# A change to a kernel

A Trainium2 kernel in raw Bass. Each change is traced through the code before it is run; then its result is given, and at the end why.

## The inputs

From the reference program:

~~~python
D_MODEL = 1024
BATCH = 1
SEQ = 256
DEPTH = 2
A_HEAD_DIM = 64
A_HEADS = D_MODEL // A_HEAD_DIM
DILATED_PAIRS = ((128, 1), (512, 4), (2048, 16))
DBLK = 128
MLA_HEADS = D_MODEL // 64
Q_RANK = 3 * D_MODEL // 8
KV_RANK = D_MODEL // 4
NOPE_DIM = 64
ROPE_DIM = 32
QK_DIM = NOPE_DIM + ROPE_DIM
V_DIM = 64
QBLK = 128
ROPE_THETA = 10000.0
N_EXPERTS = 64
N_GROUPS = 8
TOPK_GROUPS = 4
TOP_K = 6
EXPERT_DIM = D_MODEL // 4
SHARED_DIM = D_MODEL // 4
ROUTED_SCALE = 2.5
EXPERT_BLOCK = 256
NORM_EPS = 1e-6
kernel_name = 'yoco_dilated_mla_moe_adaln_block'
_drawn_inputs = setup_inputs
def setup_inputs(seed: int = 0) -> dict:
    key = jax.random.key(seed)
    ks = jax.random.split(key, 40)
    ctr = [0]
    def nxt():
        ctr[0] += 1
        return ks[ctr[0] - 1]
    f32 = jnp.float32
    D = D_MODEL
    n_a, n_b = _layer_split()
    def w(shape, fan_in, scale=1.0):
        return jax.random.normal(nxt(), shape, f32) * (scale * fan_in ** -0.5)
    def gain(shape):
        return 1.0 + 0.05 * jax.random.normal(nxt(), shape, f32)
    def small(shape, s):
        return s * jax.random.normal(nxt(), shape, f32)
    x = jax.random.normal(nxt(), (BATCH, SEQ, D), f32)
    c = jax.random.normal(nxt(), (BATCH, D), f32)
    pos = (jnp.arange(SEQ, dtype=jnp.int32)[None, :]
           + jax.random.randint(nxt(), (BATCH, 1), 0, 64, dtype=jnp.int32))
    return {
        'x': x, 'c': c, 'pos': pos,
        'ada_w': w((DEPTH, D, 6 * D), D, 0.5),
        'ada_b': small((DEPTH, 6 * D), 0.05),
        'norm1_g': gain((DEPTH, D)),
        'norm2_g': gain((DEPTH, D)),
        'a_w_qkv': w((n_a, D, 3 * A_HEADS * A_HEAD_DIM), D),
        'a_q_norm': gain((n_a, A_HEAD_DIM)),
        'a_k_norm': gain((n_a, A_HEAD_DIM)),
        'a_w_o': w((n_a, A_HEADS * A_HEAD_DIM, D), A_HEADS * A_HEAD_DIM),
        'kv_ada_w': w((D, 2 * D), D, 0.5),
        'kv_ada_b': small((2 * D,), 0.05),
        'kv_norm_g': gain((D,)),
        'kv_w_down': w((D, KV_RANK + ROPE_DIM), D),
        'kv_latent_norm': gain((KV_RANK,)),
        'kv_w_uk': w((KV_RANK, MLA_HEADS * NOPE_DIM), KV_RANK),
        'kv_w_uv': w((KV_RANK, MLA_HEADS * V_DIM), KV_RANK),
        'kv_k_norm': gain((QK_DIM,)),
        'b_w_dq': w((n_b, D, Q_RANK), D),
        'b_q_latent_norm': gain((n_b, Q_RANK)),
        'b_w_uq': w((n_b, Q_RANK, MLA_HEADS * QK_DIM), Q_RANK),
        'b_q_norm': gain((n_b, QK_DIM)),
        'b_w_o': w((n_b, MLA_HEADS * V_DIM, D), MLA_HEADS * V_DIM),
        'moe_w_router': w((DEPTH, D, N_EXPERTS), D),
        'moe_router_bias': small((DEPTH, N_EXPERTS), 0.01),
        'moe_w_gate_up': w((DEPTH, N_EXPERTS, D, 2 * EXPERT_DIM), D),
        'moe_w_down': w((DEPTH, N_EXPERTS, EXPERT_DIM, D), EXPERT_DIM),
        'moe_shared_gate_up': w((DEPTH, D, 2 * SHARED_DIM), D),
        'moe_shared_down': w((DEPTH, SHARED_DIM, D), SHARED_DIM),
    }
def setup_inputs(seed=0):
    import zlib
    import numpy as np
    out = dict(_drawn_inputs(seed))
    spreads = {}
    factors = {'kv_norm_g': 4.284,
     'kv_latent_norm': 3.358,
     'kv_k_norm': 5.584,
     'b_q_latent_norm': 4.97,
     'b_q_norm': 7.57}
    for name, (base, spread) in spreads.items():
        noise = np.random.default_rng([zlib.crc32(name.encode()), seed]).standard_normal(out[name].shape)
        drawn = base * np.exp(spread * noise) if base else spread * noise
        out[name] = __import__('jax').numpy.asarray(drawn.astype(out[name].dtype))
    for name, factor in factors.items():
        out[name] = (out[name] * factor).astype(out[name].dtype)
    return out
~~~

## The kernel

This version passes the check below. Parts that the changes do not touch are left out, as marked.

~~~python
import itertools
from contextlib import ExitStack
import numpy as np
import concourse.bass as bass
from concourse import mybir
P = 128
F32 = mybir.dt.float32
F32R = mybir.dt.float32r
I32 = mybir.dt.int32
ALU = mybir.AluOpType
ACT = mybir.ActivationFunctionType
AX_X = mybir.AxisListType.X
# ... lines 13 to 15 left out
KT = D // P
# ... lines 17 to 32 left out
ADA = 4 * 512
FIXED = 4
# ... lines 35 to 52 left out
def plan_passes():
# ... lines 54 to 56 left out
    for kind in "qqpqpqpqpxqpqpqpqpqp":
        if kind == "q":
            add_pass(*[(next(narrow), 32) for _ in range(4)])
        elif kind == "p":
            add_pass(*[(next(wide), 64) for _ in range(2)])
# ... lines 62 to 70 left out
def slots_in_turn(p):
    first = positions(p + 1)[0]
    turn = [4] + [(first + i) % 4 for i in range(4)]
    return [j % 4 if j < first else turn[(j - first) % 5] for j in range(E)]
# ... lines 75 to 79 left out
for _name, _n in (("ident", P), ("ones", P), ("quarters", 4), ("strips", 1), ("eps", 1), ("halfpi", 1),
# ... lines 81 to 94 left out
def constants():
# ... lines 96 to 102 left out
    put("ones", 1.0)
# ... lines 104 to 108 left out
    first = lambda e: E - 1 - e + 32768 * np.maximum(FIXED - e, 0)
    put("bonus_row", first(np.arange(E))[None, :])
    put("bonus_col", np.where(q < E, first(q), 0))
# ... lines 112 to 120 left out
def build(nc: bass.Bass, t: dict, out: bass.AP):
    with ExitStack() as ctx:
        sems = {}
        def sem(name):
            if name not in sems:
                sems[name] = ctx.enter_context(nc.semaphore(name))
            return sems[name]
        def sb(name, shape, dt=F32, scope=ctx):
            return scope.enter_context(nc.sbuf_tensor(name, shape, dt))
        bank = [ctx.enter_context(nc.psum_tensor(f"bank{i}", [P, 512], F32)) for i in range(8)]
# ... lines 131 to 146 left out
        csilu = sb("csilu", [P, KT])
# ... lines 148 to 151 left out
        small = sb("small", [P, 64])
        eps_c = cst[:, CO["eps"][0]:CO["eps"][1]]
        def const(name, rows=P):
            return cst[0:rows, CO[name][0]:CO[name][1]]
# ... lines 156 to 160 left out
        with ExitStack() as att:
# ... lines 162 to 172 left out
            with ExitStack() as first:
                qkn = sb("qkn", [P, 4, NT * N], scope=first)
                sq = sb("sq", [P, 2, NT * N], scope=first)
                ssq = sb("ssq", [P, 8, 8], scope=first)
                srt = sb("srt", [P, 8, 8], scope=first)
                srs = sb("srs", [P, 8, 8], scope=first)
            with ExitStack() as heads:
# ... lines 180 to 182 left out
                acc = sb("acc", [P, ADA], scope=heads)
# ... lines 184 to 266 left out
                    loads_b.append((rows_b[r:r + 1, rep * n:rep * n + n], src))
            return loads_a, loads_b
        ROWS_A, ROWS_B = rows_loads()
        chunks = []
        def chunk(name, src, k, n):
            chunks.append((name, src, k, n))
        def by_rows(w):
            return w.rearrange("(k p) n -> p k n", p=P)
        def ada_chunks(g, k0, k1):
            for k in range(k0, k1):
                src, j = (t["ada_w"][g // 3], g % 3) if g < 6 else (t["kv_ada_w"], 0)
                chunk(("ada", g, k), src.rearrange("(p k) n -> p k n", k=KT)[:, k:k + 1, j * ADA:(j + 1) * ADA], 1, ADA)
# ... lines 279 to 286 stand in the diff
            ada_chunks(g, 0, KT)
        for l in range(2):
            if l == 1:
                ada_chunks(4, 0, KT)
                kvd = by_rows(t["kv_w_down"])
                chunk(("kvd", 1, 0), kvd[:, :, 0:KVR], KT, KVR)
                chunk(("kvd", 1, 1), kvd[:, :, KVR:KVR + ROPE], KT, ROPE)
                dq = by_rows(t["b_w_dq"][0])
                chunk(("dq", 1, 0), dq[:, :, 0:256], KT, 256)
                chunk(("dq", 1, 1), dq[:, :, 256:QR], KT, QR - 256)
                chunk(("uk", 1, 0), by_rows(t["kv_w_uk"]), 2, D)
# ... lines 298 to 300 left out
            wo = by_rows(t["a_w_o"][0] if l == 0 else t["b_w_o"][0])
            for j in range(4):
                ada_chunks(ADA_IN_WO[l], 2 * j, 2 * j + 2)
                chunk(("wo", l, j), wo[:, :, j * 256:(j + 1) * 256], KT, 256)
# ... lines 305 to 307 left out
        number = {c[0]: i for i, c in enumerate(chunks)}
# ... lines 309 to 311 left out
        for l in range(2):
            a = ring_of(number[("sgu", l, 0)])
# ... lines 314 to 321 left out
        def slot(name):
            i = number[name]
# ... lines 324 to 346 left out
        def _(sp):
            def load_chunks(names):
                for name in names:
                    i = number[name]
                    _, src, k, n = chunks[i]
                    if i >= RING:
                        sp.wait_ge(sem("chunk_used"), i - RING + 1)
# ... lines 354 to 360 left out
            def gu_load(l, j, e, half):
# ... lines 362 to 364 left out
                elif GU_SLOT[j] == 4:
                    sp.wait_ge(sem("chunk_used"), number[("sgu", l, 1)] + 1)
# ... lines 367 to 392 left out
            cut = [number[("sgu", 0, 1)] + 1, len(order)]
            done = 0
            for l in range(2):
                if l == 0:
# ... lines 397 to 426 left out
                    done = number[("ada", 3, 0)]
                    load_chunks(order[9:done])
                    sp.wait_ge(sem("qkv_ps"), 12)
                else:
# ... lines 431 to 433 left out
                    load_chunks(order[done:number[("uq", 1, 0)]])
                    done = number[("uq", 1, 0)]
# ... lines 436 to 448 left out
                sp.wait_ge(sem("ada_sums"), SUMS_TURN[ADA_IN_WO[l]])
                pass_loads(l, 1)
                sp.wait_ge(sem("order"), l + 1)
                for p in range(2, NP):
                    pass_loads(l, p)
                    if p == SHARED_DOWN:
                        sp.wait_ge(sem("chunk_used"), number[("sgu", l, 1)] + 1)
# ... lines 456 to 468 left out
                if l == 0:
                    ahead = order[done:done + RING]
                    load_chunks([c for c in ahead if ring_of(number[c]) not in xg_rings])
                    sp.wait_ge(sem("routed"), 1)
                    load_chunks([c for c in ahead if ring_of(number[c]) in xg_rings])
# ... lines 474 to 478 left out
        def _(pe):
            def use(name):
                i = number[name]
                pe.wait_ge(sem(f"chunk_in{ring_of(i)}"), 16 * (i // RING + 1))
                return slot(name)
            def used(ins):
                ins.then_inc(sem("chunk_used"), 1)
            def mm(o, a, b, first, last):
                return nc.tensor.matmul(o, a, b, start=first, stop=last)
            def tr(o, a, rows=P):
                return nc.tensor.transpose(o, a, const("ident")[0:rows, 0:rows])
            def norm_transposes(n):
# ... lines 491 to 493 left out
                        for ti in range(NT):
                            k = 2 * j + kk
                            last = tr(bank[j][:, kk * N + ti * P:kk * N + (ti + 1) * P], xn[:, ti, k * P:(k + 1) * P])
                    last.then_inc(sem("xT_ps"), 1)
                if n == 3:
                    gate_half(3, 0)
                    gate_half(3, 1, 6)
                pe.wait_ge(sem("hT_dve"), 2 * n + 4)
                pe.wait_ge(sem("hT_act"), 2 * n)
            def ada_columns(g):
                pe.wait_ge(sem("row_sb"), ADA_TURN[g] + 1)
# ... lines 505 to 532 stand in the diff
            def attention(l, q_of, k_of):
                heads, pairs = H * l, H // 2 * l
                def scores(g):
                    if g >= 2:
                        pe.wait_ge(sem("s_ready"), heads + 2 * g - 2)
                    for c0, c1, kn in ((0, P, P), (P, SC, N)):
                        for h in (2 * g, 2 * g + 1):
                            last = mm(bank[h % 4][:, c0:c1], q_of(h)[:, c0:c0 + P], k_of(h)[:, 0:kn], True, True)
                    last.then_inc(sem("s_ps"), 1)
                def p_transposes(h):
                    pe.wait_ge(sem("p_norm"), heads + h + 1)
                    if h >= 2:
                        pe.wait_ge(sem("pT_sb"), heads + h - 1)
                    for c in range(3):
                        last = tr(bank[4 + h % 2][:, c * P:(c + 1) * P], p_sb[:, h % 4, c * P:(c + 1) * P])
                    last.then_inc(sem("pT_ps"), 1)
                def values(g):
                    pe.wait_ge(sem("pT_sb"), heads + 2 * g + 2)
                    if g >= 1:
                        pe.wait_ge(sem("o_sb"), pairs + g)
                    for q, c, ti in ((0, 0, 0), (1, 1, 0), (1, 2, 1)):
                        for u, h in enumerate((2 * g, 2 * g + 1)):
                            last = mm(bank[6][u * HD:(u + 1) * HD, q * P:(q + 1) * P], v_sb[:, ti, h * HD:(h + 1) * HD],
                                      pT_sb[:, h % 4, c * P:(c + 1) * P], c < 2, c != 1)
                    last.then_inc(sem("o_ps"), 1)
# ... lines 558 to 572 stand in the diff
                    if g >= 3:
                        values(g - 3)
                pe.wait_ge(sem("o_sb"), pairs + H // 2)
# ... lines 576 to 584 stand in the diff
                ada_sums(ADA_IN_WO[l])
                ada_columns(ADA_IN_WO[l])
            def experts(l):
                pe.wait_ge(sem("router_in"), 16 * 5)
                for ti in range(NT):
                    for k in range(KT):
                        last = mm(bank[4][:, ti * E:(ti + 1) * E], hT[:, k, ti * P:(ti + 1) * P], w_router[:, l, k, :],
                                  k == 0, k == KT - 1)
                last.then_inc(sem("logits"), 1)
                for j in range(4):
                    ti, half = j // 2, j % 2
                    for k in range(4):
                        last = tr(bank[j][:, k * P:(k + 1) * P], hT[:, 4 * half + k, ti * P:(ti + 1) * P])
                    last.then_inc(sem("h_ps"), 1)
                def shared_gate_up(j, f, b):
                    w = use(("sgu", l, j))
                    for k in range(KT):
                        last = mm(bank[b][:, f * N:(f + 1) * N], w[:, k, f * P:(f + 1) * P], hT[:, k, :], k == 0, k == KT - 1)
                    if f == FE // P - 1:
                        used(last)
                pe.wait_ge(sem("gate_sb"), 6 * l + 2)
# ... lines 606 to 608 left out
                mm(bank[4][:, 0:E], const("tri"), chosen[:, 0, :], True, True)
                mm(bank[4][:, E:2 * E], const("ones"), chosen[:, 0, :], True, False)
                mm(bank[4][:, E:2 * E], const("tri"), chosen[:, 1, :], False, True).then_inc(sem("ranks"), 1)
                for ti in range(NT):
                    mm(bank[5][0:E, 0:E], const("ones")[:, 0:E], chosen[:, ti, :], ti == 0, ti == NT - 1)
                for ti in range(NT):
                    last = mm(bank[5][0:E, E:E + 1], chosen[:, ti, :], const("ones")[:, 0:1], ti == 0, ti == NT - 1)
                last.then_inc(sem("counts"), 1)
                shared_gate_up(0, 1, 6)
                def gather_half(i, half, banks=(4, 7)):
                    pe.wait_ge(sem(f"sel_ready{l}"), i + 1)
                    for kk in range(4):
                        o = bank[banks[kk // 2]][:, (kk % 2) * N:(kk % 2 + 1) * N]
                        for ti in range(NT):
                            for h in (h_hi, h_lo):
                                last = mm(o, h[:, ti, 4 * half + kk, :], sel[:, ti, :], ti == 0 and h is h_hi,
                                          ti == NT - 1 and h is h_lo)
                    last.then_inc(sem(f"gath_done{l}"), 1)
                def gather_pair(p):
                    pe.wait_ge(sem(f"sel_ready{l}"), p - (NP - NP // 2 - 1))
                    for k in range(KT):
                        o = bank[4 if k < 4 else 7][:, (k % 4) * P:(k % 4 + 1) * P]
                        for ti in range(NT):
                            for h in (h_hi, h_lo):
                                last = mm(o, h[:, ti, k, :], sel[:, ti, 0:P], ti == 0 and h is h_hi, ti == NT - 1 and h is h_lo)
                    last.then_inc(sem(f"gath_done{l}"), 1)
                def gate_up(p):
# ... lines 636 to 640 left out
                    for half in range(2):
                        for j in positions(p):
                            pe.wait_ge(sem(f"gu_in{GU_SLOT[j]}{half}"), 16 * loads(GU_SLOT, l, j))
                        for k in range(half * KT // 2, (half + 1) * KT // 2):
                            for c0, w, j, _ in PASSES[p]:
                                c = P * (p % 2) + c0
                                last = mm(bank[GU_BANK[p]][c0:c0 + w, :], xg[l][p // 2 % 2][:, k, c:c + w],
                                          gu_slot[l][GU_SLOT[j]][:, k, :], k == 0, k == KT - 1)
                        last.then_inc(sem(f"gu_done{l}"), 1)
                def scatter(count, first=False, stop=False):
                    pe.wait_ge(sem(f"y_act{l}"), 2 * count)
                    pe.wait_ge(sem(f"y_dve{l}"), count)
                    for ti in range(NT):
                        for half in range(2):
                            for y in (y_hi, y_lo):
                                last = nc.tensor.matmul(bank[2 * ti + half][:, :], st[:, ti * P:(ti + 1) * P],
                                                        y[:, half * 512:(half + 1) * 512], start=first and y is y_hi,
# ... lines 658 to 669 left out
                def down(p):
# ... lines 671 to 673 left out
                    for half in range(2):
                        if half == 1 and p < NP - 2:
                            pe.wait_ge(sem(f"xg_ready{l}"), p + 3)
                        for f in range(2):
                            for c0, w, j, _ in PASSES[p]:
                                last = mm(bank[6 + half][c0:c0 + w, :], hhT[:, f, c0:c0 + w],
# ... lines 680 to 703 left out
                mm(bank[5][0:1, 128:128 + E], const("row")[0:E, :], hot[:, :], True, True).then_inc(sem("order_ps"), 1)
                mm(bank[1][0:E, 128:131], const("tri")[0:E, 0:E], flag[:, 0:3], True, False)
                mm(bank[1][0:E, 129:131], const("ones")[0:E, 0:E], flag[:, 0:2], False, False)
                mm(bank[1][0:E, 130:131], const("ones")[0:E, 0:E], flag[:, 0:1], False, True)
                mm(bank[1][0:1, 132:133], flag[:, 3:4], const("ones")[0:E, 0:1], True, True).then_inc(sem("places"), 1)
                pe.wait_ge(sem("tabT"), l + 1)
                for r in range(2):
                    for ti in range(NT):
                        last = mm(bank[0][:, (2 * r + ti) * E:(2 * r + ti + 1) * E], rtT[:, r, ti * P:(ti + 1) * P], hot[:, :],
# ... lines 713 to 717 left out
                for ti in range(NT):
                    o = bank[1][:, 256 + ti * OVER:256 + (ti + 1) * OVER]
                    mm(o, rtT[:, 0, ti * P:(ti + 1) * P], onehot[:, 4, :], True, False)
                    mm(o, const("ones")[0:E, :], onehot[:, 3, :], False, True)
                for ti in range(NT):
                    mm(bank[1][:, 384 + ti * OVER:384 + (ti + 1) * OVER], rtT[:, 1, ti * P:(ti + 1) * P], onehot[:, 4, :],
                       True, True)
                mm(bank[1][0:1, 192:192 + OVER], const("row")[0:E, :], onehot[:, 4, :], True, True).then_inc(sem("over_ps"), 1)
# ... lines 726 to 729 left out
                for p in range(1, NP):
# ... lines 731 to 739 left out
                    scatter(p, first=p == 1)
# ... lines 741 to 750 left out
                with pe.If(trips > NP):
                    with pe.Fori(NP, trips) as p:
# ... lines 753 to 757 left out
                        for k in range(KT):
                            for u in range(2):
                                last = mm(bank[5][u * C:(u + 1) * C, :], xg[l][0][:, k, u * C:(u + 1) * C],
# ... lines 761 to 765 left out
                        for half in range(2):
                            for f in range(2):
                                for u in range(2):
                                    last = mm(bank[6 + half][u * C:(u + 1) * C, :], hhT[:, f, u * C:(u + 1) * C],
# ... lines 770 to 780 left out
            def block_sums(j):
                if j:
                    pe.wait_ge(sem("mod_sb"), j)
                for s in range(2):
                    pe.wait_ge(sem(f"ada_0_in{j}{s}"), 16)
                    for k in range(2):
                        for q in range(4):
                            last = nc.tensor.matmul(bank[7][32 * q:32 * q + 1, s * N:(s + 1) * N], csilu[:, 2 * q + k:2 * q + k + 1],
# ... lines 789 to 791 left out
            def block_columns(j):
                pe.wait_ge(sem("row_sb"), j + 1)
                for m in range(4):
                    last = mm(bank[7][:, m:m + 1], ada_row[:, m * P:(m + 1) * P], const("strips"), True, True)
# ... lines 796 to 809 left out
            pe.wait_ge(sem("const_in"), 16)
            pe.wait_ge(sem("rows_in"), 16 * len(ROWS_A))
            tr(bank[0][:, 0:P], rows_a[:, :]).then_inc(sem("vcol_ps"), 1)
            pe.wait_ge(sem("csilu"), 1)
# ... lines 814 to 830 left out
            nc.tensor.transpose(bank[5][:, 0:NROWS_B], rows_b[0:NROWS_B, :], const("ident")[0:NROWS_B, 0:NROWS_B])\
# ... lines 832 to 838 left out
                        last = tr(bank[4 + c % 2][:, b2 * N + ti * P:b2 * N + (ti + 1) * P],
                                  qkn[:, c % 4, ti * N + b2 * P:ti * N + (b2 + 1) * P])
                last.then_inc(sem("qkT_ps"), 1)
            for c in range(4, 12):
                if c % 2 == 0:
                    pe.wait_ge(sem(f"qkv_in{c // 2}"), 16)
                w = qkv_w[c // 2 % 3][:, :, c % 2 * 256:c % 2 * 256 + 256]
                if c >= 5:
                    pe.wait_ge(sem("qkv_sb"), c - 4)
                for ti in range(NT):
                    for k in range(KT):
# ... lines 850 to 865 stand in the diff
            pair = lambda tt: (lambda h: tt[HD * (h % 2):HD * (h % 2) + HD, h // 2, :])
            attention(0, pair(qT), pair(kT))
            norm_transposes(1)
            experts(0)
            ada_steps(4, 0, KT)
            norm_transposes(2)
            ada_columns(4)
            for i, (name, b, n) in enumerate(((("kvd", 1, 0), 4, KVR), (("kvd", 1, 1), 5, ROPE), (("dq", 1, 0), 6, 256),
                                              (("dq", 1, 1), 7, QR - 256))):
                w = use(name)
                if b == 7:
                    pe.wait_ge(sem("mod_sb"), ADA_TURN[4] + 1)
                src = hkvT if name[0] == "kvd" else hT
                for ti in range(NT):
                    for k in range(KT):
                        last = mm(bank[b][:, ti * n:(ti + 1) * n], src[:, k, ti * P:(ti + 1) * P], w[:, k, :],
# ... lines 882 to 888 left out
            def up(name, src, kn, n, banks):
                w = use(name)
                for ti in range(NT):
                    for half, b in enumerate(banks[ti]):
                        for k in range(kn):
                            last = mm(bank[b][:, 0:n], src[:, k, ti * P:(ti + 1) * P], w[:, k, half * n:(half + 1) * n],
# ... lines 895 to 935 left out
        def _(act):
            A = ["act", 0, act]
            def after(name):
                act.wait_ge(sem("chunk_used"), number[name] + 1)
# ... lines 940 to 946 left out
            act.wait_ge(sem("c_in"), 16)
            nc.scalar.activation(csilu[:, :], c_col[:, :], ACT.Silu).then_inc(sem("csilu"), 1)
            def norm_root(n):
                if n == 0:
                    act.wait_ge(sem("x_in"), 16)
                    act.wait_ge(sem("const_in"), 16)
                else:
                    act.wait_ge(sem("x_new"), n)
                squares = junk[:, :] if n else hT[:, 0:D // N, :].rearrange("p k n -> p (k n)")
                for ti in range(NT):
                    link(A, nc.scalar.activation(squares, x[:, ti, :], ACT.Square, accum_out=small[:, ti:ti + 1]))
# ... lines 958 to 963 stand in the diff
                if g in (4, 6):
                    after(("ada", g, KT - 1))
                copy(row_of[g][:, :], bank[7][:, :]).then_inc(sem("row_sb"), 1)
            def norm(n, outs):
                norm_root(n)
                if n == 2:
                    ada_rows(4)
                act.wait_ge(sem("amp"), AMP_TURN[n])
                for j in (1, 3):
                    act.wait_ge(sem("xT_ps"), 4 * n + j + 1)
                    for a, s0, dst in outs:
                        for kk in range(2):
                            k = 2 * j + kk
                            last = nc.scalar.activation(dst[:, k, :], bank[j][:, kk * N:(kk + 1) * N], ACT.Identity,
                                                        bias=mod[:, s0 + k:s0 + k + 1], scale=amp[:, a, k:k + 1])
                    last.then_inc(sem("hT_act"), 1)
# ... lines 980 to 986 stand in the diff
                            act.wait_ge(sem("s_ready"), heads + h + 1)
                            if h >= 4:
                                act.wait_ge(sem("pT_ps"), heads + h - 3)
                            for ti, (c0, c1) in enumerate(((0, P), (P, SC))):
                                last = nc.scalar.activation(p_sb[:, h % 4, c0:c1], s_sb[:, h % 4, c0:c1], ACT.Exp,
                                                            bias=nmax[:, h, ti:ti + 1], accum_out=lsum[:, h, ti:ti + 1])
                            last.then_inc(sem("p_ready"), 1)
                    if 2 <= g < H // 2 + 2:
                        if g >= 4:
                            act.wait_ge(sem("o_ps"), pairs + g - 3)
                        for h in (2 * g - 4, 2 * g - 3):
                            act.wait_ge(sem("pT_ps"), heads + h + 1)
                            copy(pT_sb[:, h % 4, :], bank[4 + h % 2][:, 0:SC]).then_inc(sem("pT_sb"), 1)
# ... lines 1000 to 1005 stand in the diff
                nc.scalar.activation(score[:, :, :].rearrange("p t e -> p (t e)"), bank[4][:, 0:NT * E], ACT.Sigmoid)\
                    .then_inc(sem("score"), 1)
                for j in range(4):
                    act.wait_ge(sem("h_ps"), 4 * l + j + 1)
                    copy(interleaved(h_hi, j), in_order(bank[j])).then_inc(sem("h_act"), 1)
                def gathered(i, half, banks=(4, 7)):
                    act.wait_ge(sem(f"gath_done{l}"), 2 * i + half + 1)
                    for b in (1, 0):
                        k = 4 * half + 2 * b
                        last = copy(xg[l][i % 2][:, k:k + 2, :].rearrange("p k c -> p (k c)"), bank[banks[b]][:, :])
                    last.then_inc(sem(f"xg_ready{l}"), 1)
# ... lines 1017 to 1038 left out
                    y_high(p)
                act.wait_ge(sem("table"), l + 1)
                trips = act.value_load(tab_i[0:1, ITEMS:ITEMS + 1], min_val=NP, max_val=NP + OVER // 2)
                with act.If(trips > NP):
                    with act.Fori(NP, trips) as p:
                        act.wait_ge(sem(f"gath_done{l}"), p + 1)
                        for b, k in ((7, 4), (4, 0)):
                            last = copy(xg[l][0][:, k:k + 4, 0:P], bank[b][:, :].rearrange("p (k c) -> p k c", c=P))
                        last.then_inc(sem(f"xg_ready{l}"), 1)
                        silu(p, 5)
                        y_high(p)
            for j in range(4):
# ... lines 1051 to 1058 stand in the diff
                        act.wait_ge(sem("ssq"), c - 1)
                    nc.scalar.activation(sq[:, c % 2, :], bank[QKV_BANK[c % 5]][:, :], ACT.Square).then_inc(sem("sq"), 1)
                    act.wait_ge(sem("ssq"), c + 1)
                    nc.scalar.activation(srt[:, c, :], ssq[:, c, :], ACT.Sqrt, bias=eps_c, scale=1.0 / HD)\
                        .then_inc(sem("srt"), 1)
                if c >= 4:
                    b = c - 4
                    act.wait_ge(sem("qkT_ps"), b + 1)
                    src = bank[4 + b % 2][:, :]
                    if b < 4:
                        copy(qT[:, 2 * b:2 * b + 2, :].rearrange("p k n -> p (k n)"), src, scale=qk_gain[:, 0:1])\
# ... lines 1070 to 1075 stand in the diff
            act.wait_ge(sem("angles"), 1)
            for a in range(2):
                last = nc.scalar.activation(ang[:, 4 + a, :, :], ang[:, 2 + a, :, :], ACT.Sin)
            last.then_inc(sem("sines"), 1)
            norm(2, ((2, 48, hT), (4, 96, hkvT)))
            act.wait_ge(sem("lat_raw"), 1)
            for ti in range(NT):
                nc.scalar.activation(junk[:, 512 + ti * ROPE:512 + (ti + 1) * ROPE], kpe[:, ti, :], ACT.Square, accum_out=small[:, 12 + ti:13 + ti])
                link(A, nc.scalar.activation(junk[:, 0:KVR], lat_kv[:, ti, :], ACT.Square, accum_out=small[:, 8 + ti:9 + ti]))
            nc.scalar.activation(small[:, 14:16], small[:, 8:10], ACT.Sqrt, bias=eps_c, scale=1.0 / KVR)\
                .then_inc(sem("lat_rt"), 1)
            act.wait_ge(sem("lat_raw"), 2)
            for ti in range(NT):
                link(A, nc.scalar.activation(junk[:, 0:QR], lat_q[:, ti, :], ACT.Square, accum_out=small[:, 10 + ti:11 + ti]))
            nc.scalar.activation(small[:, 16:18], small[:, 10:12], ACT.Sqrt, bias=eps_c, scale=1.0 / QR)\
# ... lines 1091 to 1109 left out
            def qk_root(n):
                act.wait_ge(sem("qk_ss"), n + 1)
                r = slice(0, 32) if n == 0 else slice(8 * n - 8, 8 * n)
                nc.scalar.activation(hs_row(3 if n == 0 else 2)[:, r], hs_row(1 if n == 0 else 0)[:, r], ACT.Sqrt, bias=eps_c,
# ... lines 1114 to 1128 left out
            for g in range(8):
                act.wait_ge(sem("mT_ps"), 2 * g + 1)
                copy(qT[0:QK, 2 * g:2 * g + 2, :].rearrange("p k n -> p (k n)"), bank[g % 2][0:QK, :], scale=qk_gain[0:QK, 1:2])\
                    .then_inc(sem("mT_act"), 1)
            attention(1)
            norm(3, ((3, 72, hT),))
            experts(1)
        @block.vector
        def _(dve):
            V = ["dve", 0, dve]
            v = nc.vector
            def after(name):
                dve.wait_ge(sem("chunk_used"), number[name] + 1)
            def flat(a):
                return a.rearrange("p a b -> p (a b)")
            v.memset(bank[7][:, :], 0.0).then_inc(sem("bank_zero"), 1)
            def modulation(g, a=None, s0=None, gain=None):
                bias = col("kv_ada_b", 0, 16) if g == 6 else col("ada_b", 16 * g, 16)
                dve.wait_ge(sem("ada_ps"), ADA_TURN[g] + 1)
                v.tensor_tensor(mod[:, 16 * g:16 * g + 16], bank[7][:, 0:16], bias, ALU.add).then_inc(sem("mod_sb"), 1)
                dve.wait_ge(sem("mod_sb"), ADA_TURN[g] + 1)
                if a is not None:
                    v.scalar_tensor_tensor(out=amp[:, a, :], in0=mod[:, s0:s0 + 8], scalar=1.0, in1=gain, op0=ALU.add,
                                           op1=ALU.mult).then_inc(sem("amp"), 1)
            def gate_half(n, half, b=7):
                dve.wait_ge(sem("gate_in"), 32 * (n // 2 + 1))
                dve.wait_ge(sem("gate_ps"), 2 * n + half + 1)
                gh = gate[:, n % 2, half * 512:(half + 1) * 512]
                v.tensor_tensor(gh, bank[b][:, :], gh, ALU.add).then_inc(sem("gate_sb"), 1)
            def ada_step(g, k):
                i = number[("ada", g, k)]
                if k == 0 and g != 1:
                    dve.wait_ge(sem("ada_sums"), SUMS_TURN[g] - 1)
                dve.wait_ge(sem(f"chunk_in{ring_of(i)}"), 16 * (i // RING + 1))
                w = slot(("ada", g, k))[:, 0, :]
                if k == 0:
                    ins = v.tensor_scalar(acc[:, :], w, csilu[:, 0:1], None, ALU.mult)
                else:
                    ins = v.scalar_tensor_tensor(out=acc[:, :], in0=w, scalar=csilu[:, k:k + 1], in1=acc[:, :], op0=ALU.mult,
                                                 op1=ALU.add)
                ins.then_inc(sem("chunk_used"), 1)
                dve.wait_ge(sem("chunk_used"), i + 1)
            def norm_scale(n):
                dve.wait_ge(sem("x_rt"), n + 1)
                link(V, v.reciprocal(small[:, 4:6], small[:, 2:4]))
                for ti in range(NT):
                    v.tensor_scalar(xn[:, ti, :], x[:, ti, :], small[:, 4 + ti:5 + ti], None, ALU.mult)\
# ... lines 1176 to 1179 left out
                    modulation(3, 2, 56, col("norm1_g", 8, 8))
                if n == 3:
                    modulation(5, 3, 80, col("norm2_g", 8, 8))
                dve.wait_ge(sem("amp"), AMP_TURN[n])
                for j in (0, 2):
                    dve.wait_ge(sem("xT_ps"), 4 * n + j + 1)
                    for a, s0, dst in outs:
                        for kk in range(2):
                            k = 2 * j + kk
                            last = v.tensor_scalar(dst[:, k, :], bank[j][:, kk * N:(kk + 1) * N], amp[:, a, k:k + 1],
                                                   mod[:, s0 + k:s0 + k + 1], ALU.mult, ALU.add)
                    last.then_inc(sem("hT_dve"), 1)
# ... lines 1192 to 1202 stand in the diff
                        dve.wait_ge(sem("s_ps"), pairs + g + 1)
                        if g >= 2:
                            dve.wait_ge(sem("p_ready"), heads + 2 * g - 2)
                        if l == 0:
                            for h in both:
                                slope = float(np.exp2(np.float32(-8.0 * (h + 1) / H)))
                                last = v.scalar_tensor_tensor(out=s_sb[:, h % 4, :], in0=negrel[:, :], scalar=slope,
                                                              in1=bank[h % 4][:, 0:SC], op0=ALU.mult, op1=ALU.add)
                            link(V, last)
                        for h in both:
                            src, mask = (s_sb[:, h % 4, :], const("logcount")) if l == 0 else (bank[h % 4], const("causal"))
                            for ti, (c0, c1) in enumerate(((0, P), (P, SC))):
# ... lines 1215 to 1229 left out
                dve.wait_ge(sem("gate_sb"), 4 * l + 2)
                for c in range(4):
                    for k in (2 * c, 2 * c + 1):
                        ada_step(ADA_IN_WO[l], k)
                    after(("wo", l, c))
# ... lines 1235 to 1241 left out
            def experts(l):
# ... lines 1243 to 1293 left out
                def slots_from_1(n, w):
                    return const("slot1")[:, 0:w].unsqueeze(1).unsqueeze(1).broadcast_to([P, NT, n, w])
# ... lines 1296 to 1309 left out
                v.scalar_tensor_tensor(out=keys[:, 0, :], in0=bank[5][0:E, 0:E], scalar=float(E), in1=const("bonus_row", E),
                                       op0=ALU.mult, op1=ALU.add)
                v.tensor_copy(count[:, 0:1], bank[5][0:E, E:E + 1])
                link(V, v.scalar_tensor_tensor(out=count[:, 1:2], in0=bank[5][0:E, E:E + 1], scalar=float(E),
                                               in1=const("bonus_col", E), op0=ALU.mult, op1=ALU.add))
                link(V, v.tensor_scalar(keys[:, 1, :], keys[:, 0, :], count[:, 1:2], None, ALU.is_gt))
                link(V, v.tensor_reduce(rank[:, 0:1], keys[:, 1, :], AX_X, ALU.add))
                v.tensor_scalar(hot[:, :], const("rank_of", E), rank[:, 0:1], None, ALU.is_equal)
# ... lines 1318 to 1338 left out
                for c in range(3):
                    last = v.tensor_scalar(onehot[:, c, :], const("iota", E), place[:, c:c + 1], flag[:, c:c + 1],
# ... lines 1341 to 1410 left out
                dve.wait_ge(sem("gate_sb"), 4 * l + 4)
# ... lines 1412 to 1434 left out
                    k = 2 * j + kk
                    last = v.tensor_scalar(hT[:, k, :], bank[XT_BANK[j]][:, kk * N:(kk + 1) * N], amp[:, 0, k:k + 1], mod[:, k:k + 1],
                                           ALU.mult, ALU.add)
                last.then_inc(sem("hT_dve"), 1)
            dve.wait_ge(sem("vcol_ps"), 2)
            link(V, v.tensor_copy(vcol[:, P:NROWS], bank[5][:, 0:NROWS_B]))
            link(V, v.memset(qk_gain[:, 1:2], QK ** -0.5))
            link(V, v.tensor_tensor(qk_gain[:, 0:1], col("a_q_norm"), col("a_k_norm"), ALU.mult))
            link(V, v.tensor_scalar(qk_gain[:, 0:1], qk_gain[:, 0:1], HD ** -0.5, None, ALU.mult))
            link(V, v.scalar_tensor_tensor(out=qk_gain[0:HD, 1:2], in0=col("b_q_norm", rows=HD), scalar=QK ** -0.5,
                                           in1=col("kv_k_norm", rows=HD), op0=ALU.mult, op1=ALU.mult))
# ... lines 1446 to 1460 stand in the diff
                    link(V, v.tensor_copy(pos_qf[:, :], pos_q[:, :]))
                    v.tensor_scalar(negrel[:, 0:P], pos_kf[:, 0:P], pos_qf[:, 0:1], None, ALU.subtract)
                    link(V, v.tensor_scalar(negrel[:, P:SC], pos_kf[:, :], pos_qf[:, 1:2], None, ALU.subtract))
                if c < 8:
# ... lines 1465 to 1471 stand in the diff
                        dve.wait_ge(sem("qkT_ps"), c - 3)
                    v.tensor_tensor(qkn[:, c % 4, :].rearrange("p (g d) -> p g d", d=HD),
                                    bank[QKV_BANK[c % 5]][:, :].rearrange("p (g d) -> p g d", d=HD),
                                    srs[:, c, :].unsqueeze(2).broadcast_to([P, 8, HD]), ALU.mult).then_inc(sem("qkv_sb"), 1)
                else:
                    dve.wait_ge(sem("qkv_ps"), c + 1)
                    v.tensor_copy(v_sb[:, :, (c - 8) * N:(c - 7) * N], bank[QKV_BANK[c % 5]][:, :].rearrange("p (t n) -> p t n", t=NT))\
                        .then_inc(sem("qkv_sb"), 1)
                for g, k in turns:
                    ada_step(g, k)
            attention(0)
            norm(1, ((1, 24, hT),))
            experts(0)
            for ti in range(NT):
                link(V, v.tensor_scalar(ang[:, 0, ti, :], const("inv"), pos_qf[:, ti:ti + 1], None, ALU.mult))
# ... lines 1487 to 1505 left out
            for n, (lat, s0) in enumerate(((lat_kv, 14), (lat_q, 16))):
                dve.wait_ge(sem("lat_rt"), n + 1)
                link(V, v.reciprocal(small[:, s0 + 4:s0 + 6], small[:, s0:s0 + 2]))
                for ti in range(NT):
                    last = v.tensor_scalar(lat[:, ti, :], lat[:, ti, :], small[:, s0 + 4 + ti:s0 + 5 + ti], None, ALU.mult)
# ... lines 1511 to 1533 left out
            v.tensor_tensor(hs_rs[:, 1, :, :], hs_rs[:, 1, :, :], small[:, 12:14].unsqueeze(2).broadcast_to([P, NT, H]), ALU.add)\
# ... lines 1535 to 1576 left out
            gate_half(3, 0)
            gate_half(3, 1, 6)
# ... lines 1579 to 1599 left out
~~~

## The check

Each version is built for the chip and then run in the instruction-level simulator with its race detector on. The run must end, and the outputs must be finite and agree with the reference within bounds. A version can fail by a data race, a semaphore race, a deadlock, NaN or inf, wrong values, a read of memory that it has not written, or a refusal by the build. The simulator fills memory that was never written with NaN and refuses most reads of bytes that still belong to an earlier tile. The race detector takes semaphore waits and drains, with what follows from them, as order. Queue order serves between TensorE's matmuls and transposes, except in the row-tile case below; on another engine it does not order a compute instruction's write after an earlier compute instruction's read, whatever the distance. It also counts as data races, when nothing orders them, two engines on one PSUM bank and 32-partition quadrant, reads included; two matmuls from different row tiles of one tiling mode into one bank and quadrant; and two Pool instructions in which different Q7 cores both read or both write the same 16 partitions, the cores being counted from each operand's start partition. A wait on an engine's compute instruction covers its earlier compute instructions. Most reads of SBUF or PSUM bytes last written under another tensor's name are refused, padding included.

## Change 1, to the kernel above

~~~diff
--- before.py
+++ after.py
@@ -279,8 +279,7 @@
         ADA_IN_WO = (3, 5)
         ADA_TURN = {1: 4, 2: 5, 6: 6, 3: 7, 4: 8, 5: 9}
         AMP_TURN = {1: 5, 2: 7, 3: 8}
-        SUMS_TURN = {1: 1, 2: 2, 6: 3, 3: 4, 5: 5}
-        BY_SUMS = {1: KT, 2: KT, 6: 4, 3: KT, 5: KT}
+        SUMS_TURN = {1: 1, 2: 2, 3: 3, 5: 4}
         GATES_BY = {1: 0, 2: 2, 6: 4, 3: 4, 4: 4, 5: 6}
         GATE_GROUP = (1, 2, 4, 5)
         for g in (1, 2, 6):
@@ -505,28 +504,28 @@
                 for m in range(4):
                     last = mm(bank[7][:, m:m + 13:4], row_of[g][:, m * P:(m + 1) * P], const("quarters"), True, True)
                 last.then_inc(sem("ada_ps"), 1)
-            def ada_sums(g, stop=True):
+            def ada_sums(g):
                 pe.wait_ge(sem("mod_sb"), ADA_TURN[g])
                 pe.wait_ge(sem("gate_sb"), GATES_BY[g])
-                pe.wait_ge(sem("chunk_used"), number[("ada", g, BY_SUMS[g] - 1)] + 1)
+                pe.wait_ge(sem("chunk_used"), number[("ada", g, KT - 1)] + 1)
                 for q in range(4):
-                    last = mm(bank[7][32 * q:32 * q + 1, :], const("ones")[:, 0:1], acc[:, q * 512:(q + 1) * 512], True, stop)
+                    last = mm(bank[7][32 * q:32 * q + 1, :], const("ones")[:, 0:1], acc[:, q * 512:(q + 1) * 512], True, True)
                 last.then_inc(sem("ada_sums"), 1)
-            def ada_steps(g, k0, k1, first=0):
+            def ada_steps(g, k0, k1):
                 if k0 == 0:
                     pe.wait_ge(sem("mod_sb"), ADA_TURN[g])
                     pe.wait_ge(sem("gate_sb"), GATES_BY[g])
                 for k in range(k0, k1):
                     w = use(("ada", g, k))
                     for q in range(4):
-                        last = mm(bank[7][32 * q:32 * q + 1, :], csilu[:, k:k + 1], w[:, 0, q * 512:(q + 1) * 512], k == first,
+                        last = mm(bank[7][32 * q:32 * q + 1, :], csilu[:, k:k + 1], w[:, 0, q * 512:(q + 1) * 512], k == 0,
                                   k == KT - 1)
                     used(last)
             def gate_half(n, half, b=7):
                 g = GATE_GROUP[n]
                 q = 2 * (n % 2) + half
                 pe.wait_ge(sem("mod_sb"), ADA_TURN[g] + 1)
-                if b == 7:
+                if n != 1 and b == 7:
                     pe.wait_ge(sem("gate_sb"), 2 * n + half)
                 mm(bank[b][:, :], const("quarters")[:, q:q + 1].broadcast_to([P, P]), row_of[g][:, :], True, True)\
                     .then_inc(sem("gate_ps"), 1)
@@ -558,15 +557,19 @@
                 for g in range(H // 2 + 3):
                     if g < H // 2:
                         scores(g)
-                        if g < 2:
-                            gate_half(2 * l + 1 - l, g)
-                        if l == 0 and g == 2:
-                            ada_sums(6, stop=False)
-                            ada_steps(6, 4, 6, first=None)
-                        if l == 0 and g == 3:
-                            ada_steps(6, 6, KT, first=None)
-                        if l == 0 and g == 4:
-                            ada_columns(6)
+                        if l == 0 and g == 0:
+                            ada_columns(2)
+                        if l == 0 and g == 1:
+                            gate_half(1, 0, 6)
+                            gate_half(1, 1, 7)
+                        if l == 0 and 3 <= g < 8:
+                            ada_steps(6, *((0, 1), (1, 3), (3, 5), (5, 7), (7, 8))[g - 3])
+                        if l == 1 and g < 2:
+                            gate_half(2, g)
+                    if g == 3:
+                        pe.wait_ge(sem("gate_sb"), 2 * l + 4)
+                    if l == 0 and g == 8:
+                        ada_columns(6)
                     if 2 <= g < H // 2 + 2:
                         p_transposes(2 * g - 4)
                         p_transposes(2 * g - 3)
@@ -576,9 +579,9 @@
                 for c in range(4):
                     w = use(("wo", l, c))
                     for ti in range(NT):
-                        if ti == 1:
-                            pe.wait_ge(sem("chunk_used"), number[("wo", l, c)])
                         for k in range(KT):
+                            if ti == 1 and k == KT - 1:
+                                pe.wait_ge(sem("chunk_used"), number[("wo", l, c)])
                             last = mm(bank[WO_BANK[c]][:, ti * N:(ti + 1) * N], hT[:, k, ti * P:(ti + 1) * P], w[:, k, :],
                                       k == 0, k == KT - 1)
                     used(last)
@@ -850,16 +853,14 @@
                         last = mm(bank[QKV_BANK[c % 5]][:, ti * N:(ti + 1) * N], hT[:, k, ti * P:(ti + 1) * P], w[:, k, :],
                                   k == 0, k == KT - 1)
                 last.then_inc(sem("qkv_ps"), 1)
-                if c == 6:
+                if c == 7:
                     ada_sums(1)
-                if c == 7:
+                if c == 8:
                     ada_columns(1)
-                if c in (8, 9):
-                    gate_half(0, c - 8)
-                if c == 10:
+                if c in (9, 10):
+                    gate_half(0, c - 9)
+                if c == 11:
                     ada_sums(2)
-                if c == 11:
-                    ada_columns(2)
                 qk_transposes(c - 4)
             pe.wait_ge(sem("qkv_sb"), 12)
             pe.wait_ge(sem("qkT_sb"), 8)
@@ -958,6 +959,8 @@
                 nc.scalar.activation(small[:, 2:4], small[:, 0:2], ACT.Sqrt, bias=eps_c, scale=1.0 / D)\
                     .then_inc(sem("x_rt"), 1)
             norm_root(0)
+            def root_table(l):
+                nc.scalar.activation(small[:, 30 + l:31 + l], eps_c, ACT.Sqrt)
             def ada_rows(g):
                 if g in SUMS_TURN:
                     act.wait_ge(sem("ada_sums"), SUMS_TURN[g])
@@ -980,7 +983,7 @@
             def attention(l):
                 heads, pairs = H * l, H // 2 * l
                 for g in range(H // 2 + 3):
-                    if l == 0 and g == 4:
+                    if l == 0 and g == 8:
                         ada_rows(6)
                     if g < H // 2:
                         for h in (2 * g, 2 * g + 1):
@@ -1000,6 +1003,7 @@
                     if g >= 3:
                         act.wait_ge(sem("o_ps"), pairs + g - 2)
                         copy(hT[:, g - 3, :], bank[6][:, 0:N]).then_inc(sem("o_sb"), 1)
+                root_table(l)
                 ada_rows(ADA_IN_WO[l])
             def experts(l):
                 act.wait_ge(sem("logits"), l + 1)
@@ -1051,8 +1055,8 @@
                 act.wait_ge(sem("ada_0_used"), j + 1)
                 copy(ada_row[:, :], bank[7][:, :]).then_inc(sem("row_sb"), 1)
             for c in range(12):
-                if c in (7, 11):
-                    ada_rows(c // 4)
+                if c == 8:
+                    ada_rows(1)
                 if c < 8:
                     act.wait_ge(sem("qkv_ps"), c + 1)
                     if c >= 2:
@@ -1070,6 +1074,7 @@
                             .then_inc(sem("qkT_sb"), 1)
                     else:
                         copy(kT[:, 2 * b - 8:2 * b - 6, :].rearrange("p k n -> p (k n)"), src).then_inc(sem("qkT_sb"), 1)
+            ada_rows(2)
             attention(0)
             norm(1, ((1, 24, hT),))
             experts(0)
@@ -1192,11 +1197,14 @@
             def attention(l):
                 heads, pairs = H * l, H // 2 * l
                 for g in range(H // 2 + 1):
-                    if g == 0 and l == 0:
+                    if g == 1 and l == 0:
                         modulation(2, 1, 32, col("norm2_g", 0, 8))
-                    if g in (1, 2):
-                        gate_half(l + 1, g - 1)
-                    if g == 5 and l == 0:
+                    if g == 2 and l == 0:
+                        gate_half(1, 0, 6)
+                        gate_half(1, 1, 7)
+                    if g in (1, 2) and l == 1:
+                        gate_half(2, g - 1)
+                    if g == 8 and l == 0:
                         modulation(6, 4, 104, col("kv_norm_g", 0, 8))
                     if g < H // 2:
                         both = (2 * g, 2 * g + 1)
@@ -1446,15 +1454,14 @@
             dve.wait_ge(sem("csilu"), 1)
             chunks_1_2 = [(g, k) for g in (1, 2) for k in range(KT)]
             BY_DVE = {c: chunks_1_2[c:c + 1] for c in range(4)}
-            BY_DVE.update({c: chunks_1_2[2 * c - 4:2 * c - 2] for c in range(4, 8)})
-            BY_DVE[8], BY_DVE[9] = chunks_1_2[12:15], chunks_1_2[15:16]
-            BY_DVE[10], BY_DVE[11] = [(6, k) for k in range(3)], [(6, 3)]
+            BY_DVE.update({4: chunks_1_2[4:6], 5: chunks_1_2[6:8]})
+            BY_DVE.update({c: chunks_1_2[2 * c - 6:2 * c - 4] for c in range(7, 11)})
             for c in range(12):
-                turns = iter(BY_DVE[c])
-                if c == 8:
+                turns = iter(BY_DVE.get(c, ()))
+                if c == 9:
                     modulation(1)
-                if c in (9, 10):
-                    gate_half(0, c - 9)
+                if c in (10, 11):
+                    gate_half(0, c - 10)
                 if c == 6:
                     dve.wait_ge(sem("mask_in"), 16 * 3)
                     link(V, v.tensor_copy(pos_kf[:, :], pos_k[:, :]))
@@ -1465,7 +1472,8 @@
                     dve.wait_ge(sem("sq"), c + 1)
                     v.tensor_reduce(ssq[:, c, :], sq[:, c % 2, :].rearrange("p (g d) -> p g d", d=HD), AX_X, ALU.add)\
                         .then_inc(sem("ssq"), 1)
-                    ada_step(*next(turns))
+                    if c < 6:
+                        ada_step(*next(turns))
                     dve.wait_ge(sem("srt"), c + 1)
                     link(V, v.reciprocal(srs[:, c, :], srt[:, c, :]))
                     if c >= 4:
~~~

### Trace

1. Hunks in order.
 - Tables: `SUMS_TURN` loses group 6 and 3, 5 become 3, 4; `BY_SUMS` goes.
 - PE helpers: `ada_sums` always stops and waits for all KT chunks; `ada_steps` starts at k == 0; `gate_half` skips its `gate_sb` wait for n == 1.
 - PE attention: `ada_columns(2)` at g 0, `gate_half(1, ·)` into banks 6 and 7 at g 1, `ada_steps(6)` at g 3 to 7, `ada_columns(6)` at g 8, a `gate_sb` wait at g 3.
 - PE wo: the `chunk_used` wait moves before the last matmul.
 - PE qkv loop: sums, columns and gates of groups 1 and 2 move later.
 - ACT: new `root_table` writes `small[:, 30 + l]`; `ada_rows` calls move.
 - DVE attention: modulation and gates move.
 - DVE qkv loop: a new `BY_DVE`.

2. Chunk coverage. `chunks_1_2` has 16 entries. c = 0..3 take 0..3; c = 4 takes 4:6; c = 5 takes 6:8; c = 7 takes 8:10; c = 8, 10:12; c = 9, 12:14; c = 10, 14:16. c = 6 and 11 are empty, and `.get(c, ())` serves them. For c < 6 one item goes in the middle and the rest at the tail; at c = 7 both go at the tail. All 16 run once, in order.

3. Can `acc` be overwritten before its sums are read? `ada_step(2, 0)` waits `ada_sums >= 1`; PE's `ada_sums(1)` at c 7 first needs `chunk_used >= 8`, met by DVE's c 5. `ada_step(3, 0)` waits 3 - 1 = 2, group 2's sums. `ada_step(5, 0)` waits 3, group 3's. SP's wait through `SUMS_TURN[ADA_IN_WO[l]]` becomes 3 and 4, the true counts. Group 6 no longer uses `acc`. Closed.

4. Deadlock in the qkv loop? PE c 7 needs `qkv_sb >= 3`, then sums(1). DVE c 7 publishes its `qkv_sb` before the step that waits for the sums. ACT at c 8 copies bank 7 into the row, `row_sb` = 5. PE c 8 `ada_columns(1)` needs 5 and gives `ada_ps` 5. DVE c 9 `modulation(1)` gives `mod_sb` 5. PE c 9 `gate_half(0, 0)` needs 5 and `gate_sb >= 0`. DVE c 10 reads it, `gate_sb` 1. PE c 10 half 1 needs 1; DVE c 11 gives 2. PE c 11 `ada_sums(2)` needs `mod_sb` 5, `gate_sb` 2, `chunk_used` 16, the last from DVE c 10. Each PE `qkv_ps` increment precedes that turn's extra work, so DVE c 9 and 10 are fed. No cycle.

5. Does SP starve this chain? The load of `gate` is in lines left out. Before the change PE's c 9 gate already needed DVE's first gate, hence `gate_in`, ahead of the twelfth `qkv_ps`; SP waits for 12 only after `load_chunks(order[9:done])`. The load therefore lies before that wait, though its place relative to the chunk loads is not printed. `RING` is not printed either.

6. Bank 7 after the loop. ACT's `ada_rows(2)` now follows c 11 and waits `ada_sums` 2; that wait covers PE's earlier reads of row 1 too. `row_sb` becomes 6. PE g 0 `ada_columns(2)` waits 6 before writing bank 7; DVE g 1 `modulation(2)` waits `ada_ps` 6 and gives `mod_sb` 6. PE g 1 waits 6 before both gate halves.

7. Is dropping the `gate_sb` wait for n == 1 a conflict? Bank 7: its last DVE read is `modulation(2)`, covered by `mod_sb` 6, and the earlier gate reads are before it (`ada_sums(2)` waited `gate_sb` 2). Bank 6: if the qkv accumulations use it, `pe.wait_ge(sem("qkv_sb"), 12)` ends their DVE reads, and those follow ACT's squares. DVE at g 2 waits `gate_ps` 3 for bank 6 and 4 for bank 7: 2*1 + 0 + 1 and 2*1 + 1 + 1. Closed.

8. Next writers of these banks. Bank 6: `values(0)` at g 3 comes after `pe.wait_ge(sem("gate_sb"), 2 * l + 4)`, 4 for l = 0. Bank 7: `ada_steps(6, 0, 1)` waits `gate_sb >= GATES_BY[6]` = 4. DVE raises 3 and 4 at the head of g 2; PE reaches g 3 after p_transposes(0) and (1), fed by the head normalisation outside the printed lines, and DVE's g 2 head asks nothing of PE's g 3. For l = 1 the value is 6: gates 2,0 and 2,1 at DVE g 1 and 2 follow PE g 0 and 1; no cycle.

9. Does accumulation of group 6 stay whole? The turns are (0,1), (1,3), (3,5), (5,7), (7,8): eight k, start at k 0, stop at 7. Four outputs at partitions 0, 32, 64, 96 lie in different quadrants, so each start clears only its own bits; the Trainium skill's PSUM page gives the zero region as bank times quadrants written. Scores, transposes and values use banks 0 to 6, so nothing disturbs bank 7.

10. Is `chunk_used` raced between DVE and PE? DVE's 16th increment precedes PE's `ada_sums(2)`, which waits for 16. PE then raises 17 to 24 for group 6. DVE's `ada_step(3, 0)` comes after g 8's `modulation(6)`, which waits `ada_ps` 7 from `ada_columns(6)`, issued after those steps. Ordered.

11. g 8. ACT's `ada_rows(6)` skips the sums wait, since 6 left `SUMS_TURN`, but `after(("ada", g, KT - 1))` covers the full accumulation. ACT g 7 needs `pT_ps` 12 and `o_ps` 5, both from PE g 7; nothing from PE g 8. PE g 8 waits `row_sb` 7, then DVE g 8 proceeds; p_transposes(12) needs heads normalised in DVE g 7. `ada_sums(3)` waits `mod_sb` 7, which `modulation(6)` gives. `amp` order stays 2, 6, 3. No cycle.

12. wo wait. With c = 0 only the final matmul and its `used` need DVE's two chunks first; the wait precedes both. The bank was already written by ti 0 before the old wait, so the wait guarded no bank. Increment order holds.

13. `root_table`: ACT Sqrt of `eps_c` into one column of the 64-wide `small`. `norm_root(0)` already waited `const_in`, so the source is written. Printed uses of `small` reach column 21; columns 30 and 31 have no printed reader or writer. Legal SBUF operands on ScalarE.

14. DVE's removed mid-turn step for c ≥ 6 took along only a chunk wait; `srt` is still waited and the reciprocal is linked. The modulation at c 9 is ahead of DVE's `qkv_ps` 10 wait, which is harmless.

15. The riskiest new access is `gate_half(1, 0, 6)` writing bank 6 without a gate wait. `qkv_sb` 12 closes it before, and the g 3 wait for `gate_sb` 4 closes it after. Counts match everywhere traced; the remaining doubt is in unprinted SP lines and hidden columns of `small`. A pass is forecast.

Verdict before the run: it passes the check (chance of passing: 85 in 100).

### Result

The version passed the check. It also gave the right result on a Trainium2 chip.

## Why change 1 passed

A near version failed with a data race:

~~~text
RaceCondition: Single-core race (core 0)
WRITE(small) without proper synchronization with prior op WRITE(small) which is DVE instruction #1, but this WRITE is only synchronized with DVE instructions through #0.
Prior Instruction I-10227 : DVE Memset out=[dt.float32@small_set:[[64, 128], [1, 64]]] mode=Const constant=0 
Current Instruction I-9300 : ACT Activation wait:S[const_in]>=16 out=[dt.float32@hT_set:[[2048, 128], [1, 1024]], dt.float32@small_set:[[64, 128], [1, 1]]] in=[dt.float32@x_set:[[2048, 128], [1, 1024]], 0, 1, 0] func=ActivationFunctionType.Square  update:S[chain_act]++1
~~~

From that version to this one:

~~~diff
--- before.py
+++ after.py
@@ -960,6 +960,6 @@
                     .then_inc(sem("x_rt"), 1)
             norm_root(0)
-            def root_table():
-                nc.scalar.activation(small[:, 20:21], small[:, 21:22], ACT.Sqrt)
+            def root_table(l):
+                nc.scalar.activation(small[:, 30 + l:31 + l], eps_c, ACT.Sqrt)
             def ada_rows(g):
                 if g in SUMS_TURN:
@@ -1004,5 +1004,5 @@
                         act.wait_ge(sem("o_ps"), pairs + g - 2)
                         copy(hT[:, g - 3, :], bank[6][:, 0:N]).then_inc(sem("o_sb"), 1)
-                root_table()
+                root_table(l)
                 ada_rows(ADA_IN_WO[l])
             def experts(l):
@@ -1147,5 +1147,4 @@
             def flat(a):
                 return a.rearrange("p a b -> p (a b)")
-            v.memset(small[:, :], 0.0)
             v.memset(bank[7][:, :], 0.0).then_inc(sem("bank_zero"), 1)
             def modulation(g, a=None, s0=None, gain=None):
~~~

The added ACT instruction is the easiest place to break: `nc.scalar.activation(small[:, 30 + l:31 + l], eps_c, ACT.Sqrt)`. Its input is `eps_c`, constants that ACT already waited for through `const_in` inside `norm_root(0)`. Its output is one column per layer, 30 or 31, that no other printed line uses. So it needs neither an initial value nor another engine's order.

The near version read `small[:, 21:22]`. Among the printed lines, that column is first written by DVE's reciprocal at `s0` = 16 (columns 20 and 21), after `attention(0)`. The likely purpose of `v.memset(small[:, :], 0.0)` was to fill it; no run of the read without that memset is shown.

The message names the pair: DVE's Memset over all 64 columns, and ACT's first Square, whose `accum_out` writes one column of `small`. Of DVE, ACT was synchronised only through instruction #0; the memset was #1. `const_in` is no wait on DVE. The deciding rule, from the check and the message, is that two engines' writes to the same bytes need a wait between them. Reading `eps_c` removes the need for the memset, and the memset goes.

Elsewhere, bank 6 is closed by `gate_sb` 4 before `values(0)`.

The trace in hindsight. The forecast was right. Step 13 decided the point that the near run exposes: `eps_c` is already waited for, printed uses of `small` stop at column 21, and columns 30 and 31 stand apart. Step 15 called the bank 6 gate the riskiest access; the near run broke at `small` instead. Step 14 is wrong on one point: before the change, the mid-turn step at c 6 was `ada_step(2, 0)`, so the `ada_sums` wait left that place too, not only a chunk wait; it now stands with that step at the tail of c 7. Step 5 rested on left-out SP lines, step 7 on the unprinted bank table, step 8 and step 11 on the unprinted head normalisation, step 13 on hidden columns. The pass settles these for the simulator, and the stated chip result was correct too. The trace named no fault.

To carry over. When a dummy activation is added, check that its input is already written and waited for on its own engine and that its output column is private. A memset added to supply that input must itself be ordered with every other engine's first write to the same bytes.
